# A change to a kernel

A Trainium2 kernel in raw Bass. Each change is traced through the code before it is run; then its result is given, and at the end why.

## The inputs

From the reference program:

~~~python
D_MODEL = 2048
BATCH = 1
SEQ = 256
DEPTH = 2
PLE_DIM = 256
ROPE_THETA = 10000.0
NORM_EPS = 1e-6
Q_BLOCK = 128
NEG = -1e30
FORCE = 1e6
GLA_HEADS = 8
GLA_DK = 64
GLA_DV = 128
GLA_GATE_RANK = 16
GLA_TAU = 16.0
GLA_CHUNK = 64
MLA_HEADS = 8
MLA_Q_RANK = 512
MLA_KV_RANK = 512
MLA_NOPE = 128
MLA_ROPE = 64
MLA_V = 128
NSA_HEADS = 16
NSA_KV_GROUPS = 4
NSA_HPG = NSA_HEADS // NSA_KV_GROUPS
NSA_HEAD_DIM = 128
NSA_CMP_LEN = 32
NSA_CMP_STRIDE = 16
NSA_SEL_LEN = 64
NSA_SEL_TOPK = 16
NSA_WINDOW = 512
NSA_SEL_QCHUNK = 32
FFN_HIDDEN = -(-8 * D_MODEL // (3 * 256)) * 256
AB_SPLITS = (GLA_HEADS * GLA_DK, GLA_HEADS * GLA_DK, GLA_HEADS * GLA_DV, GLA_HEADS * GLA_DV,
             GLA_GATE_RANK, MLA_Q_RANK, MLA_KV_RANK, MLA_ROPE)
AB_IN = sum(AB_SPLITS)
AB_MIX = GLA_HEADS * GLA_DV + MLA_HEADS * MLA_V
NSA_KV_W = NSA_KV_GROUPS * NSA_HEAD_DIM
NSA_SPLITS = (NSA_HEADS * NSA_HEAD_DIM,) + (NSA_KV_W,) * 6 + (3 * NSA_HEADS,)
NSA_IN = sum(NSA_SPLITS)
~~~

The reference program's inputs, by name, type and shape:

~~~text
x: float32 [1, 256, 2048]
p: float32 [2, 1, 256, 256]
positions: int32 [1, 256]
ln_mix_pre: float32 [2, 2048]
ln_mix_post: float32 [2, 2048]
ln_ffn_pre: float32 [2, 2048]
ln_ffn_post: float32 [2, 2048]
ab_w_in: float32 [1, 2048, 4176]
gla_w_alpha_up: float32 [1, 16, 512]
gla_b_alpha: float32 [1, 512]
gla_norm_w: float32 [1, 128]
mla_q_norm_w: float32 [1, 512]
mla_w_uq: float32 [1, 512, 1536]
mla_kv_norm_w: float32 [1, 512]
mla_w_ukv: float32 [1, 512, 2048]
ab_w_out: float32 [1, 2048, 2048]
nsa_w_in: float32 [1, 2048, 5168]
nsa_b_gate: float32 [1, 48]
nsa_cmp_pos: float32 [1, 2, 32, 128]
nsa_cmp_w1: float32 [1, 2, 4096, 128]
nsa_cmp_w2: float32 [1, 2, 128, 128]
nsa_w_out: float32 [1, 2048, 2048]
ffn_w_gate: float32 [2, 2048, 5632]
ffn_w_up: float32 [2, 2048, 5632]
ffn_w_down: float32 [2, 5632, 2048]
ple_w_gate: float32 [2, 2048, 2048]
ple_b_gate: float32 [2, 2048]
ple_w_proj: float32 [2, 256, 2048]
~~~

## The kernel

This version passes the check below. Parts that the changes do not touch are left out, as marked.

~~~python
from contextlib import ExitStack
import numpy as np
import concourse.bass as bass
from concourse import mybir
from concourse.alu_op_type import AluOpType as ALU
F32 = mybir.dt.float32
F32R = mybir.dt.float32r
U32 = mybir.dt.uint32
I32 = mybir.dt.int32
ACT = mybir.ActivationFunctionType
AX = mybir.AxisListType
P = 128
D = 2048
SEQ = 256
NT = SEQ // P
KC = D // P
FFN = 5632
PLE = 256
# ... lines 19 to 31 left out
ZC0, ZC1, ZC2, QG, UQN, UQR, UKK, UKV, KG, VG, GG, OUT0 = 0, 1, 2, 3, 4, 6, 7, 9, 11, 12, 14, 16
FFN0 = OUT0 + 6
GROUPS = (4, 4, 3)
FFN_SLOTS = sum(2 * n + 4 for n in GROUPS)
L1 = FFN0 + FFN_SLOTS + 6
SKC, SVC, SKS, SW1, SKW, SVS, SVW, SGT, SQ, OUT1 = (L1 + i for i in (0, 1, 2, 3, 4, 5, 6, 7, 8, 12))
FFN1 = OUT1 + 6
OUTS, FFNS = (OUT0, OUT1), (FFN0, FFN1)
# ... lines 40 to 45 left out
TQ = {}
_n = 0
for _name, _k in (("mix0", 8), ("cqkv", 4), ("gla", 4), ("p0", 1), ("ffn0", 8), ("hid0", 22), ("ple0", 8),
                  ("mix1", 8), ("p1", 1), ("ffn1", 8), ("hid1", 22), ("ple1", 8)):
    TQ[_name] = _n
# ... lines 51 to 54 left out
def ffn_base(layer, g):
    return FFNS[layer] + sum(2 * n + 4 for n in GROUPS[:g])
MLA_STEPS = 4
# ... lines 58 to 82 stand in the diff
    return 1 if UQN <= s < KG or any(s in p for p in PROJ) else 4
BASE = [0]
for _s in range(NSLOTS):
# ... lines 86 to 101 stand in the diff
    def loop(self, s):
        self.less = 4 * s - BASE[s]
    def __call__(self, s):
# ... lines 105 to 115 left out
        self.eng, self.sem, self.n, self.i, self.per, self.base = eng, sem, 0, None, 0, 0
# ... lines 117 to 126 left out
def build(nc, T):
# ... lines 128 to 131 left out
    nsa_in, nsa_out = rows(T["nsa_w_in"][0]), rows(T["nsa_w_out"][0])
# ... lines 133 to 139 left out
    with ctx:
# ... lines 141 to 146 left out
        def sem(name):
            return ctx.enter_context(nc.semaphore(name))
# ... lines 149 to 165 left out
        ss = sb("ss", [P, NT, 4])
# ... lines 167 to 169 left out
        rt = sb("rt", [P, 2, 512])
# ... lines 171 to 211 left out
        Fm, PJ = zt("Fm", 0, [P, NT, D]), zt("PJ", 16384, [P, NT, D])
        Eb, Hb = zt("Eb", 32768, [P, NT, 512]), zt("Hb", 36864, [P, NT, 512])
        wbc, pp = zt("wbc", 40960, [P, D]), zt("pp", 49152, [P, NT, PLE])
        PXh, PXl = zt("PXh", 51200, [P, 2, SEQ], F32R), zt("PXl", 53248, [P, 2, SEQ], F32R)
        XA, XB, PX = (XAh, XAl), (XBh, XBl), (PXh, PXl)
        XIN, XMID = (XA, XB), (XB, XA)
        PG = ctx.enter_context(nc.psum_tensor("PG", [P, 2, NT, 512], F32))
        MB = ctx.enter_context(nc.psum_tensor("MB", [P, 4, 512], F32))
# ... lines 220 to 225 left out
        evac_a, evac_v = sem("evac_a"), sem("evac_v")
# ... lines 227 to 232 left out
        sq_done = sem("sq_done")
        mul_done = sem("mul_done")
# ... lines 235 to 238 left out
        end_add, end_tanh = sem("end_add"), sem("end_tanh")
        zn_ok, kr_ok, qr_ok = sem("zn_ok"), sem("kr_ok"), sem("qr_ok")
# ... lines 241 to 246 stand in the diff
        ga_ps, ga_t, ga_n, ga_l, ga_ok = (sem(n) for n in ("ga_ps", "ga_t", "ga_n", "ga_l", "ga_ok"))
        gb_ps, ge_a, ge_v = sem("gb_ps"), sem("ge_a"), sem("ge_v")
# ... lines 249 to 269 left out
        def _(sp):
# ... lines 271 to 280 left out
            def unit(s, j, src, kc, ncol):
                if not (isinstance(s, int) and U(s) + j < 4):
                    sp.wait_ge(lo_ready, U(s) + (j - 3))
                place = U.place(s, j)
                dst = raw[:, place, 0:kc * ncol].rearrange("p (c n) -> p c n", c=kc)
                sp.dma_start(dst, src).then_inc(raw_in[place], 16)
            def k_units(s, w, col, ncol=512, kc=4, c0=0, wrap=KC):
                for j in range(4):
                    c = (c0 + j * kc) % wrap
                    unit(s, j, w[:, c:c + kc, bass.ds(col, ncol)], kc, ncol)
            for n, s in enumerate((ZC0, ZC1, ZC2)):
                for j in range(4):
                    if n == 0:
                        c = slice(512 * j, 512 * j + 512)
                        sp.dma_start(h[:, :, c], x_d[:, :, c]).then_inc(x_in[j], 16)
                    unit(s, j, ab_in[:, 4 * j:4 * j + 4, 3072 + W_ZC * n:3072 + W_ZC * n + W_ZC], 4, W_ZC)
                if n == 0:
                    for dst, src in start:
                        sp.dma_start(dst, src, allow_slow_non_contiguous=True).then_inc(start_in, 16)
                    for dst, src in late:
                        sp.dma_start(dst, src).then_inc(const_in, 16)
            k_units(QG, ab_in, 0)
            for n in range(7):
                src = uq[:, :, 512 * n:512 * n + 512] if n < 3 else ukv[:, :, 512 * (n - 3):512 * (n - 3) + 512]
                unit(UQN + n, 0, src, 4, 512)
            for n in range(5):
                k_units(KG + n, ab_in, 512 * (n + 1))
            for layer in range(2):
                if layer == 0:
                    for n in range(4):
                        k_units(OUTS[0] + n, ab_out, 512 * n, c0=8)
                else:
# ... lines 313 to 321 stand in the diff
                for g, n in enumerate(GROUPS):
                    b, p0 = ffn_base(layer, g), sum(GROUPS[:g])
                    with sp.Fori(0, n) as i:
                        k_units(i * 2 + b, wg[layer], i * 512 + 512 * p0)
                        k_units(i * 2 + (b + 1), wu[layer], i * 512 + 512 * p0)
                    with sp.Fori(0, 4) as i:
                        k_units(i + (b + 2 * n), wd[layer], i * 512, kc=n, c0=4 * p0, wrap=FFN)
                for i in (2, 3):
                    unit(PROJ[layer][i], 0, plp[layer][:, 0:2, 512 * i:512 * i + 512], 2, 512)
                U.loop(GATE[layer])
                with sp.Fori(0, 4) as i:
# ... lines 333 to 346 left out
            for i in range(3):
                sp.wait_ge(h_ok, 5 + i)
                sp.dma_start(out_d[:, :, 512 * i:512 * i + 512], h[:, :, 512 * i:512 * i + 512]).then_inc(out_st, 16)
            for m in range(NT):
                sp.wait_ge(h_ok, 8 + m)
                sp.dma_start(out_d[:, m, 1536:D], h[:, m, 1536:D]).then_inc(out_st, 16)
            sp.wait_ge(out_st, 80)
# ... lines 354 to 396 left out
        @block.tensor
        def _(pe):
# ... lines 399 to 408 stand in the diff
                            t = nc.tensor.transpose(MB[:, k, o:o + P], src(2 * b + c, m), ident[:, :])
                    t.then_inc(tx_ps, 1)
            def unit(s, j, X, kc=4, ncol=512, need=None, par=None, pos=None, banks=None, fine=False, mid=None, half=False):
                pe.wait_ge(hi_ready, U(s) + (j + 1))
                par = s % 2 if par is None else par
                pos = j if pos is None else pos
                bank = (lambda m: PG[:, par, m, 0:ncol]) if banks is None else banks
                k = U.place(s, j) % 2
                def product(x, w, c, m):
                    chunk = max(pos, 0) * kc + c
                    return mm(bank(m), X[x][:, chunk, m * P:(m + 1) * P], w[:, k, c * ncol:(c + 1) * ncol],
                              start=x == 0 and w is wh and c == 0 and pos in (0, -1),
                              stop=w is wl and c == kc - 1 and pos in (3, -1))
                for c in range(kc):
                    if need is not None and (c == 0 or fine and c == 2):
                        pe.wait_ge(tx_hi, need - 1 + c // 2 if fine else need)
                    for m in range(NT):
                        last = product(0, wh, c, m)
                if mid and mid[0] == 1:
                    mid[1]()
                if need is not None:
                    pe.wait_ge(tx_lo, need)
                if half:
                    pe.wait_ge(lo_ready, U(s) + (j + 1))
                    for m in range(NT):
                        for x, w in ((1, wh), (0, wl)):
                            for c in range(kc):
                                last = product(x, w, c, m)
                        if m == 0:
                            last.then_inc(half_done, 1)
                else:
                    for x, w in ((1, wh), (0, wl)):
                        if w is wl:
                            pe.wait_ge(lo_ready, U(s) + (j + 1))
                        for c in range(kc):
                            for m in range(NT):
                                last = product(x, w, c, m)
                        if x == 1 and mid and mid[0] == 2:
                            mid[1]()
                last.then_inc(unit_done, 1)
# ... lines 449 to 461 left out
            def banks_free(s):
                if isinstance(s, int) and s < 2:
                    return
                pe.wait_ge(evac_a, s - 1)
                pe.wait_ge(evac_v, s - 1)
            def mla_step(t):
                if t:
                    pe.wait_ge(att_v, t)
                if t > 1:
                    pe.wait_ge(pt_sb, min(t - 1, MLA_STEPS))
# ... lines 472 to 496 left out
            def nsa_step(t):
                if t == 0:
                    pe.wait_ge(kt_sb, 4)
                if 2 <= t:
                    g, j = (t - 2) // 4, (t - 2) % 4
                    pe.wait_ge(pt_sb, MLA_STEPS + t - 1)
# ... lines 503 to 512 left out
                if t in CP_STEP:
                    pe.wait_ge(cs_ok, CP_STEP[t] + 1)
# ... lines 515 to 518 left out
                if t < NSA_STEPS:
                    g, j = t // 4, t % 4
                    if t:
                        pe.wait_ge(mx_ok, MLA_STEPS + t)
# ... lines 523 to 530 left out
                if 1 <= t <= NSA_STEPS:
# ... lines 532 to 534 left out
                    pe.wait_ge(pct_sb, sum(c <= t for c in CP_STEP))
# ... lines 536 to 628 left out
            def gap(s, j):
# ... lines 630 to 635 left out
                if (s, j) == (UQR + 2, 0):
# ... lines 637 to 639 left out
                    pe.wait_ge(tx_lo, TQ["gla"])
# ... lines 641 to 645 left out
                if (s, j) in MLA_AT:
                    t = MLA_AT[(s, j)]
                    if t == 0:
                        pe.wait_ge(qrt_sb, 1)
                        pe.wait_ge(evac_a, UKK + 2)
                        pe.wait_ge(evac_v, UKK + 2)
                    if t == 2:
                        pe.wait_ge(evac_a, UKV + 2)
                        pe.wait_ge(evac_v, UKV + 2)
                    mla_step(t)
                if (s, j) in GLA_AT:
                    if GLA_AT[(s, j)] == 0:
                        pe.wait_ge(att_v, MLA_STEPS + 2)
                    gla_gap(GLA_AT[(s, j)])
                if (s, j) == (OUT0, 1):
                    pe.wait_ge(go_ok, 1)
                    transpose_in(lambda c, m: gg[:, m, c * P:(c + 1) * P], 4, TQ["gla"], 4)
# ... lines 663 to 669 stand in the diff
                    if k == 1:
                        pe.wait_ge(evac_a, SVC + 1)
                    if k:
# ... lines 673 to 675 left out
                if (s, j) == (SW1 + 1, 2):
                    pe.wait_ge(ge_ok, 1)
                    pe.wait_ge(tx_lo, TQ["p1"])
# ... lines 679 to 718 left out
            def crossing(pr, X, q, ready, need=None):
# ... lines 720 to 722 left out
                def ready_and_free(b, m):
                    if b in (2, 3):
                        pe.wait_ge(evac_a, pr + 1)
# ... lines 726 to 730 left out
            for s in range(1, OUT0):
                banks_free(s)
                for j in range(units(s)):
# ... lines 734 to 743 left out
                    if (s, j) == (QG, 3):
                        pe.wait_ge(tx_lo, TQ["gla"])
                    gap(s, j)
            for layer in range(2):
                s0 = OUTS[layer]
                if layer == 0:
                    banks_free(s0)
                    for j in range(4):
                        if j == 0:
                            pe.wait_ge(att_v, MLA_STEPS + 2)
                        if j >= 2:
                            pe.wait_ge(tx_lo, TQ["gla"] + 2 * j - 2)
                        unit(s0, j, XB)
# ... lines 757 to 769 stand in the diff
                q = TQ[f"ffn{layer}"]
                crossing(PROJ[layer][0], XIN[layer], q, updated(20 * layer), need=q)
                U.loop(FFNS[layer])
                for g, n in enumerate(GROUPS):
                    b = ffn_base(layer, g)
                    q0 = TQ[f"hid{layer}"] + 2 * sum(GROUPS[:g])
                    def hid_in(p):
                        pe.wait_ge(evac_v, p * 2 + (b + 2))
# ... lines 778 to 842 left out
        def _(act):
# ... lines 844 to 848 left out
            def split(s, j, w=None):
                w = w or width(s)
                place = U.place(s, j)
                act.wait_ge(raw_in[place], U.landed(s, j))
# ... lines 853 to 862 stand in the diff
                        for c in range(2):
                            k = 2 * b + c
                            last = A(X[:, c0 + k, :], src[:, c * SEQ:(c + 1) * SEQ], ACT.Copy,
                                     scale=vcol[:, col + k:col + k + 1])
                        last.then_inc(tx_hi, 1)
            def fresh_slot(s, X, name, col=None, after=lambda j: None, first=0):
                for j in range(first, 4):
                    split(s, j)
                    split_in(X, 2, TQ[name], 0, col, 2 * j, 4)
                    after(j)
            def norm_sums(k):
# ... lines 874 to 879 left out
                for m in range(NT):
                    A(Fm[:, m, :], h[:, m, :], ACT.Square, accum_out=ss[:, m, 0:1]).then_inc(ssq, 1)
            def scaled(dst, src, k):
                A(dst, src, ACT.Copy, scale=rsd[:, k, 0:1]).then_inc(evac_a, 1)
# ... lines 884 to 903 left out
            def nsa_stage(t):
                if t >= 2:
                    act.wait_ge(pv_done, MLA_STEPS + t - 1)
                    A(XMID[1][0][:, t - 2, :], MB[:, 2, 0:SEQ], ACT.Copy).then_inc(o_hi, 1)
# ... lines 908 to 913 left out
                if 1 <= t <= NSA_STEPS:
                    act.wait_ge(pt_done, MLA_STEPS + t)
                    A(PT1[:, :, :], MB[:, 2:4, 0:384], ACT.Copy).then_inc(pt_sb, 1)
            def gla_stage(k):
# ... lines 918 to 923 left out
                if k == 1:
# ... lines 925 to 927 left out
                    A(rt[:, :, :], MB[:, 2:4, :], ACT.Exp).then_inc(ge_a, 1)
# ... lines 929 to 940 left out
            def evac(s):
                act.wait_ge(unit_done, U.end(s))
                src = PG[:, s % 2, 0, :]
                if s in (ZC0, ZC1, ZC2):
                    if s == ZC0:
                        act.wait_ge(pw_done, 1)
                    scaled(zc[:, 0, W_ZC * s:W_ZC * (s + 1)], src[:, 0:W_ZC], 0)
                elif s in (UQN, UQN + 1, UKK, UKK + 1):
                    t, c = (QnT, 4 * (s - UQN)) if s < UKK else (KnT, 4 * (s - UKK))
                    A(flat(t[:, c:c + 2, :]), src, ACT.Copy).then_inc(evac_a, 1)
                elif s in (GG, GG + 1):
                    act.wait_ge(ge_v, 1)
                    if s == GG + 1:
                        act.wait_ge(evac_v, GG + 1)
                    act.wait_ge(rs_ok, 1)
                    for m in range(NT):
                        last = A(rt[:, m, :], PG[:, s % 2, m, :], ACT.Tanh, scale=rsh[:, 0, m:m + 1])
                    last.then_inc(evac_a, 1)
                elif s in COPY0:
                    t, c = COPY0[s]
                    w = shape_of(s)[1]
                    if s in (UKV, UKV + 1):
                        A(t[:, 0, c:c + w], src[:, 0:w], ACT.Copy).then_inc(evac_a, 1)
                    else:
                        scaled(t[:, 0, c:c + w], src[:, 0:w], 0 if s < L1 else 2)
                elif s == SVC:
                    act.wait_ge(pw_done, POW.index("mix1") + 1)
                    scaled(KB[:, 1, 0, :], src, 2)
                elif s == SW1:
                    act.wait_ge(ge_x, 1)
                    A(GU[:, :, :], GU[:, :, :], ACT.Tanh, scale=GELU_C / 2).then_inc(ge_e, 1)
                    act.drain().then_inc(evac_a, 1)
                elif s == SGT:
                    act.wait_ge(evac_v, SGT + 1)
                    A(gates[:, :, :], gates[:, :, :], ACT.Tanh, scale=0.5).then_inc(gx_e, 1)
                    act.drain().then_inc(evac_a, 1)
                else:
                    act.drain().then_inc(evac_a, 1)
            def at_gap(k):
                if k == (QG, 2):
                    act.wait_ge(tx_ps, TQ["cqkv"] + 1)
# ... lines 982 to 995 left out
                if k == (OUT0, 1):
                    split_in(XBh, 4, TQ["gla"], 8, banks=4)
                    act.wait_ge(go_ok, 1)
# ... lines 999 to 1005 stand in the diff
                    A(flat((kcT, vcT, ksT, kwT)[n][:, :, :]), flat(MB[:, 2:4, :]), ACT.Copy).then_inc(kt_sb, 1)
                if k == (SW1 + 2, 2):
                    act.wait_ge(c2_ps, 1)
                    A(flat(KcT[:, :, :]), MB[:, 0, 0:P], ACT.Copy).then_inc(c2_a, 1)
                for op, g in NSA_AT.get(k, ()):
                    if op == "qt":
                        act.wait_ge(qt_ps, g + 1)
                        A(flat(QT[:, g % 2, :, :]), flat(PG[:, (SQ + g) % 2, :, :]), ACT.Copy).then_inc(qt_sb, 1)
                    if op == "cs":
                        act.wait_ge(cs_in, g + 1)
# ... lines 1016 to 1022 stand in the diff
            def stage(s, j):
                if j == evac_stage(s):
                    evac(s - 1)
                if (s, j) == (ZC1, 1):
                    act.wait_ge(ang_ok, 1)
                    A(sinT[:, :, :], ang[:, :, :], ACT.Sin)
                    A(cosT[:, :, :], kk[:, :, :], ACT.Sin).then_inc(trig_ok, 1)
                for k in STAGED_ACT.get((s, j), ()):
                    at_gap(k)
                if (s, j) in ((SKC + 1, 3), (SVC + 1, 3)):
                    n = s - SKC - 1
                    act.wait_ge(bt_ok, n + 1)
                    A(BL[:, n, :, 0, :], BT[:, :, :], ACT.Copy).then_inc(bh_ok, 1)
# ... lines 1036 to 1050 left out
            split_in(XAh, 2, TQ["mix0"], 0, 0, 0, 4)
# ... lines 1052 to 1054 left out
            for s in range(1, OUT0 + 1):
                for j in range(units(s)):
                    split(s, j)
                    stage(s, j)
            stage(OUT0, 4)
            for layer in range(2):
                s0 = OUTS[layer]
# ... lines 1062 to 1070 stand in the diff
                        for j in range(4):
                            split(i + (s0 + 1), j)
# ... lines 1073 to 1087 stand in the diff
                    src = PG[:, pr[i] % 2, :, :] if i % 2 else MB[:, 2:4, :]
                    A(PJ[:, :, i * 512:i * 512 + 512], src, ACT.Copy).then_inc(evac_a, 1)
                split(pr[0], 0, 1024)
                s = s0 + 3
                act.wait_ge(half_done, 2 * layer + 1)
                A(rt[:, 0, :], PG[:, s % 2, 0, :], ACT.Square, accum_out=ss[:, 0, 3:4]).then_inc(sq_done, 1)
                act.wait_ge(unit_done, U.end(s))
                A(rt[:, 1, :], PG[:, s % 2, 1, :], ACT.Square, accum_out=ss[:, 1, 3:4]).then_inc(evac_a, 1)
                split(pr[1], 0, 1024)
                act.wait_ge(evac_v, s + 1)
# ... lines 1098 to 1103 left out
                for g, n in enumerate(GROUPS):
                    b = ffn_base(layer, g)
                    q0 = TQ[f"hid{layer}"] + 2 * sum(GROUPS[:g])
                    def gate_tanh(s):
                        act.wait_ge(unit_done, U.end(s))
                        act.wait_ge(evac_v, s)
# ... lines 1110 to 1113 left out
                        last.then_inc(evac_a, 1)
                    def down_panel(i, g, d):
                        s = i + d
                        if g == 0:
                            act.wait_ge(unit_done, U.end(s))
                            A(Fm[:, 0, bass.ds(i * 512, 512)], PG[:, s % 2, 0, :], ACT.Copy).then_inc(evac_a, 1)
                            return
                        act.drain().then_inc(evac_a, 1)
                        if g == 2:
                            act.wait_ge(add_done, i + (4 * layer + 1))
                            A(rt[:, 0, :], Fm[:, 0, bass.ds(i * 512, 512)], ACT.Square,
                              scale=rsq[:, 1 + 2 * layer, 0:1], accum_out=ss[:, 0, bass.ds(i, 1)]).then_inc(sq_done, 1)
                            act.wait_ge(evac_v, s + 1)
                            A(rt[:, 1, :], Fm[:, 1, bass.ds(i * 512, 512)], ACT.Square,
                              scale=rsq[:, 1 + 2 * layer, 1:2], accum_out=ss[:, 1, bass.ds(i, 1)]).then_inc(sq_done, 1)
# ... lines 1129 to 1139 left out
                    with act.Fori(0, n - 1) as i:
# ... lines 1141 to 1143 left out
                        act.drain().then_inc(evac_a, 1)
# ... lines 1145 to 1156 left out
                    act.drain().then_inc(evac_a, 1)
# ... lines 1158 to 1166 left out
                def gate_panel(i):
                    act.wait_ge(evac_v, i + (gt0 + 1))
                    A(Eb[:, :, :], Eb[:, :, :], ACT.Tanh, scale=0.5).then_inc(evac_a, 1)
# ... lines 1170 to 1198 left out
                for i in range(4):
# ... lines 1200 to 1202 left out
                            gate_panel(i)
                    split_in(XIN[1][0], 2, TQ["mix1"], 0, 32, 2 * i, 4)
# ... lines 1205 to 1215 stand in the diff
            step = Steps(v, dve_step)
            U = Ring()
            def flat(t):
                return t.rearrange("p a t -> p (a t)")
            def split(s, j, w=None):
                v.wait_ge(hi_ready, U(s) + (j + 1))
                w = w or width(s)
                place = U.place(s, j)
# ... lines 1224 to 1233 stand in the diff
                                        ALU.subtract).then_inc(tx_lo, 1)
                    else:
                        for c in range(2):
                            k = 2 * b + c
                            last = V.scalar_tensor_tensor(
                                X[1][:, c0 + k, :], src[:, c * SEQ:(c + 1) * SEQ], vcol[:, col + k:col + k + 1],
                                X[0][:, c0 + k, :].bitcast(F32), ALU.mult, ALU.subtract)
                        last.then_inc(tx_lo, 1)
# ... lines 1242 to 1264 left out
            def scaled(dst, src, k):
                V.tensor_scalar(dst, src, rsd[:, k, 1:2], None, ALU.mult).then_inc(evac_v, 1)
# ... lines 1267 to 1278 left out
            def rope(src, dst, cos, sin, hd, done, par_sem):
                for m in range(NT):
                    n = 512 // (2 * hd)
                    a, b = (rt[:, k, :].rearrange("p (h x e) -> p h x e", x=2, e=hd) for k in range(2))
                    cs, sn = (t[:, m, ::64 // hd].rearrange("p (h x e) -> p h x e", h=1, x=1)
# ... lines 1284 to 1297 left out
            def softmax(t, SP, scale, gate=None, meanwhile=lambda: None):
                v.wait_ge(s_done, t + 1)
# ... lines 1300 to 1306 stand in the diff
                v.wait_ge(exp_ok, t + 1)
                step(V.reciprocal(sm[:, 8:12], sm[:, 4:8]))
# ... lines 1309 to 1326 left out
            def nsa_stage(t, meanwhile):
                if t >= 2:
                    v.wait_ge(o_hi, MLA_STEPS + t - 1)
# ... lines 1330 to 1335 left out
            def gla_stage(k):
# ... lines 1337 to 1343 left out
                if k == 1:
                    v.wait_ge(evac_a, KG + 1)
# ... lines 1346 to 1351 left out
                    V.tensor_tensor(kg[:, :, :], kg[:, :, :], rt[:, :, :], ALU.mult).then_inc(ge_v, 1)
# ... lines 1353 to 1391 left out
            def evac(s):
                v.wait_ge(unit_done, U.end(s))
                cur[0] = s
                par = s % 2
# ... lines 1396 to 1398 left out
                elif s in (UQN, UQN + 1, UKK, UKK + 1):
                    t, c = (QnT, 4 * (s - UQN)) if s < UKK else (KnT, 4 * (s - UKK))
                    V.tensor_copy(flat(t[:, c + 2:c + 4, :]), src).then_inc(evac_v, 1)
# ... lines 1402 to 1405 left out
                elif s in (GG, GG + 1):
                    v.wait_ge(evac_a, s + 1)
                    c = 512 * (s - GG)
                    V.scalar_tensor_tensor(gg[:, :, c:c + 512], rt[:, :, :], 1.0, PG[:, par, :, :],
                                           ALU.add, ALU.mult).then_inc(evac_v, 1)
                    v.wait_ge(evac_v, s + 1)
# ... lines 1412 to 1417 left out
                elif s in COPY0:
                    t, c = COPY0[s]
                    w = shape_of(s)[1]
                    if s in (UKV, UKV + 1):
                        V.tensor_copy(t[:, 1, c:c + w], src[:, 0:w]).then_inc(evac_v, 1)
                    else:
                        scaled(t[:, 1, c:c + w], src[:, 0:w], 0 if s < L1 else 2)
                elif s == SVC:
                    scaled(KB[:, 1, 1, :], src, 2)
                    v.wait_ge(evac_v, s + 1)
# ... lines 1428 to 1441 left out
                elif s == SW1:
                    step(V.tensor_copy(GU[:, :, :], PG[0:60, par, :, P:2 * P]))
                    V.tensor_tensor(GX[:, :, :], PG[0:60, par, :, 0:P], GU[:, :, :], ALU.add).then_inc(evac_v, 1)
                    v.wait_ge(evac_v, s + 1)
# ... lines 1446 to 1451 left out
                elif s == SGT:
# ... lines 1453 to 1457 left out
                    last.then_inc(evac_v, 1)
                    v.wait_ge(gx_e, 1)
                    step(V.tensor_scalar(gates[:, :, :], gates[:, :, :], 1.0, 0.5, ALU.add, ALU.mult))
            def lowrank_sums(k):
                for m in range(NT):
                    x = zc[:, m, 16 + 512 * k:528 + 512 * k]
                    step(V.tensor_tensor_reduce(out=rt[:, 0, :], in0=x, in1=x, scale=1.0, scalar=0.0,
                                                op0=ALU.mult, op1=ALU.add,
                                                accum_out=pwi[:, 2 * k + m:2 * k + m + 1]))
# ... lines 1467 to 1473 left out
            def rope_kr():
                v.wait_ge(trig_ok, 1)
                for m in range(NT):
                    x = zc[:, m, 1040:1104].rearrange("p (x e) -> p x e", x=2)
                    a, b = (rt[:, k, 0:64].rearrange("p (x e) -> p x e", x=2) for k in range(2))
                    cs, sn = (t[:, m, ::2].rearrange("p (x e) -> p x e", x=1).broadcast_to([P, 2, 32])
# ... lines 1480 to 1489 left out
            def compressed(g):
# ... lines 1491 to 1498 left out
                col = lambda k: cst[:, k, :].rearrange("p (a n) -> p a n", n=1).broadcast_to([P, 8, 16])
                step(V.tensor_reduce(cst[:, 0, :], c8, AX.X, ALU.max))
                V.tensor_tensor(c8, c8, col(0), ALU.subtract).then_inc(cs_in, 1)
# ... lines 1502 to 1532 left out
            def at_gap(k):
                if k == (QG, 2):
                    split_in(XB, 4, TQ["cqkv"], 0, 64)
                if k in MLA_AT:
                    mla_stage(MLA_AT[k])
                if k in GLA_AT:
                    gla_stage(GLA_AT[k])
# ... lines 1540 to 1546 stand in the diff
                        last = V.tensor_copy(GE[:, kv, :, 0:NCMP], MB[:, 0, 64 * kv:64 * kv + 60].rearrange(
                            "p (g n) -> p g n", g=4))
                    last.then_inc(gl_ok, 1)
# ... lines 1550 to 1556 left out
                for op, g in NSA_AT.get(k, ()):
                    if op == "cs":
                        compressed(g)
                    if op == "st":
# ... lines 1561 to 1567 stand in the diff
                    angles()
                    norm_ready(0)
                if (s, j) == (SKC + 1, 0):
                    norm_stats(2)
                    norm_ready(2)
                    for m in range(NT):
                        for t in (cosT, sinT):
                            last = V.tensor_scalar(t[:, m, :], t[:, m, :], rsd[:, 2, m:m + 1], None, ALU.mult)
                    step(last)
                if (s, j) == (ZC2, 2):
                    v.wait_ge(evac_a, ZC1 + 1)
                    lowrank_sums(0)
                if (s, j) == (QG, 1):
                    v.wait_ge(evac_a, ZC2 + 1)
                    lowrank_sums(1)
                    V.tensor_scalar(pwi[:, 0:4], pwi[:, 0:4], 1.0 / 512, EPS, ALU.mult, ALU.add).then_inc(pw_req, 1)
                if (s, j) == (QG, 2):
                    lowrank_scale()
                if (s, j) == (QG, 3):
                    rope_kr()
                if (s, j) == (OUT0, 1):
# ... lines 1589 to 1594 stand in the diff
                    if n:
                        v.wait_ge(bh_ok, 1)
                    src = (kcT, vcT)[n][:, :, :].rearrange("p g (n l) -> p l g n", l=16)
                    for a in range(2):
                        c = 32 * n + 16 * a
                        pos = posT[:, c:c + 16].rearrange("p (l g n) -> p l g n", g=1, n=1).broadcast_to([P, 16, 4, 15])
                        last = V.tensor_tensor(BT[:, 16 * a:16 * a + 16, :].rearrange("p l (g n) -> p l g n", g=4),
                                               src[:, :, :, a:a + 15], pos, ALU.add)
                    last.then_inc(bt_ok, 1)
                    v.wait_ge(bh_ok, n + 1)
                    v.wait_ge(bt_ok, n + 1)
                    V.tensor_tensor(BL[:, n, :, 1, :], BT[:, :, :], BL[:, n, :, 0, :].bitcast(F32),
                                    ALU.subtract).then_inc(bl_ok, 1)
# ... lines 1608 to 1610 left out
            for j in range(1, 4):
                split(0, j)
                split_in(XA, 2, TQ["mix0"], 0, 0, 2 * j, 4)
            for s in range(1, OUT0 + 1):
                for j in range(units(s)):
                    split(s, j)
                    stage(s, j)
            stage(OUT0, 4)
            for layer in range(2):
                s0 = OUTS[layer]
                def mixer_panel(i, done=None):
                    s = i + s0
# ... lines 1623 to 1631 stand in the diff
                        for j in range(4):
                            split(i + (s0 + 1), j)
# ... lines 1634 to 1646 stand in the diff
                    V.tensor_tensor(Fm[:, 1, 1536:D], PG[:, s % 2, 1, :], wbc[:, 1536:D], ALU.mult).then_inc(evac_v, 1)
                    split(pr[1], 0, 1024)
                    v.wait_ge(evac_v, s + 1)
                    v.sem_inc(evac_v, 2)
                split(pr[0], 0, 1024)
                v.wait_ge(half_done, 2 * layer + 1)
                v.wait_ge(sq_done, 12 * layer + 4)
                V.tensor_tensor(Fm[:, 0, 1536:D], PG[:, s % 2, 0, :], wbc[:, 1536:D], ALU.mult).then_inc(mul_done, 1)
                v.wait_ge(mul_done, 4 * layer + 4)
                v.wait_ge(evac_a, s + 1)
# ... lines 1657 to 1661 left out
                for g, n in enumerate(GROUPS):
                    b = ffn_base(layer, g)
                    q0 = TQ[f"hid{layer}"] + 2 * sum(GROUPS[:g])
                    def silu(s):
                        v.wait_ge(evac_a, s + 1)
                        V.scalar_tensor_tensor(Eb[:, :, :], Eb[:, :, :], 1.0, PG[:, b % 2, :, :],
                                               ALU.add, ALU.mult).then_inc(evac_v, 1)
                    def hidden(s):
                        v.wait_ge(unit_done, U.end(s))
                        v.wait_ge(evac_v, s)
                        V.tensor_tensor(Hb[:, :, :], Eb[:, :, :], PG[:, (b + 1) % 2, :, :],
                                        ALU.mult).then_inc(evac_v, 1)
                    def down_panel(i, g, d):
# ... lines 1675 to 1677 left out
                        if g == 0:
                            V.tensor_copy(Fm[:, 1, c], PG[:, s % 2, 1, :]).then_inc(evac_v, 1)
# ... lines 1680 to 1683 left out
                        V.tensor_tensor(Fm[:, 1, c], PG[:, s % 2, 1, :], Fm[:, 1, c], ALU.add).then_inc(evac_v, 1)
                    def weigh(i):
                        c = bass.ds(i * 512, 512)
                        v.wait_ge(wbc_in, 16 * (3 * layer + 2))
                        for m in range(NT):
                            v.wait_ge(sq_done, i * 2 + (12 * layer + 5 + m))
# ... lines 1690 to 1740 left out
                def gate_add(i):
# ... lines 1742 to 1746 left out
                    V.tensor_tensor(Eb[:, 1, :], PG[:, s % 2, 1, :], wbc[:, c], ALU.add).then_inc(evac_v, 1)
                def gate_mul(i):
                    s, c = i + gt0, bass.ds(i * 512, 512)
                    v.wait_ge(evac_a, s + 1)
# ... lines 1751 to 1762 left out
                V.tensor_tensor(Fm[:, 0, c], PG[:, s % 2, 0, :], Fm[:, 0, c], ALU.add).then_inc(add_done, 1)
                v.wait_ge(unit_done, U.end(s))
                V.tensor_tensor(Fm[:, 1, c], PG[:, s % 2, 1, :], Fm[:, 1, c], ALU.add).then_inc(evac_v, 1)
                v.wait_ge(evac_v, s + 1)
                v.sem_inc(evac_v, 2)
                v.wait_ge(sq_done, 12 * layer + 12)
# ... lines 1769 to 1773 left out
                if layer == 1:
# ... lines 1775 to 1784 left out
                    def end_in(m):
                        V.tensor_tensor(Eb[:, m, :], PG[:, s % 2, m, :], wbc[:, c], ALU.add).then_inc(end_add, 1)
# ... lines 1787 to 1801 left out
                for i in range(4):
                    for j in range(4):
                        if j == 1:
                            gate_add(i)
                        split(gt0 + 1 + i, j)
# ... lines 1807 to 1817 stand in the diff
    nc = bacc.Bacc("TRN2", target_bir_lowering=False, num_devices=1, dynamic_dma_scratch_size=1024)
    arrays, tensors = {}, {}
# ... lines 1820 to 1835 left out
~~~

## The check

Each version is built for the chip and then run in the instruction-level simulator with its race detector on. The run must end, and the outputs must be finite and agree with the reference within bounds. A version can fail by a data race, a semaphore race, a deadlock, NaN or inf, wrong values, a read of memory that it has not written, or a refusal by the build. The simulator fills memory that was never written with NaN and refuses most reads of bytes that still belong to an earlier tile. The race detector takes semaphore waits and drains, with what follows from them, as order. Queue order serves between TensorE's matmuls and transposes, except in the row-tile case below; on another engine it does not order a compute instruction's write after an earlier compute instruction's read, whatever the distance. It also counts as data races, when nothing orders them, two engines on one PSUM bank and 32-partition quadrant, reads included; two matmuls from different row tiles of one tiling mode into one bank and quadrant; and two Pool instructions in which different Q7 cores both read or both write the same 16 partitions, the cores being counted from each operand's start partition. A wait on an engine's compute instruction covers its earlier compute instructions. Most reads of SBUF or PSUM bytes last written under another tensor's name are refused, padding included.

## Change 1, to the kernel above

~~~diff
--- before.py
+++ after.py
@@ -58,25 +58,19 @@
 NSA_STEPS = 16
 MLA_AT = {(UKV + 2, 1): 0, (UKV + 2, 3): 1, (UKV + 3, 1): 2, (UKV + 3, 3): 3, (UKV + 4, 1): 4, (UKV + 4, 3): 5}
 def nsa_plan():
-    plan, t = {}, 0
-    for g in range(3):
-        for j in range(4):
-            ops = [("qt", g)] if j == 1 else [("cs", g)] if j == 2 else []
-            if (g, j) >= (0, 3):
-                ops.append(("st", t))
-                t += 1
-            plan[(SQ + 1 + g, j)] = ops
-    plan[(SQ + 3, 3)] += [("st", t)]
-    plan[(OUT1, 0)] = [("qt", 3), ("st", t + 1)]
-    plan[(OUT1, 1)] = [("cs", 3), ("st", t + 2)]
-    for k, gap in enumerate(((OUT1, 2), (OUT1, 3), (OUT1, 3), (OUT1 + 1, 0), (OUT1 + 1, 1), (OUT1 + 1, 1))):
-        plan.setdefault(gap, []).append(("st", t + 3 + k))
-    assert t + 3 + k == NSA_STEPS + 1
+    plan = {}
+    for g in range(4):
+        plan[(SQ + 1 + g, 1) if g < 3 else (OUT1, 0)] = [("qt", g)]
+        plan[(SQ + 1 + g, 2) if g < 3 else (OUT1, 1)] = [("cs", g)]
+    gaps = [(s, j) for s in range(SQ + 1, OUT1 + 2) for j in range(4)][2:]
+    assert len(gaps) == NSA_STEPS + 2
+    for t, gap in enumerate(gaps):
+        plan.setdefault(gap, []).append(("st", t))
     return plan
 NSA_AT = nsa_plan()
-PP_AT = {(OUT0, 2): 0, (OUT1 + 1, 2): 1}
-OUT_UNITS = ((0, 0), (0, 1), (1, 0), (1, 1), (0, 2), (1, 2), (0, 3), (1, 3))
-CP_STEP = {0: 0, 4: 1, 8: 2, 12: 3}
+PP_AT = {(OUT0, 2): 0, (OUT1 + 2, 2): 1}
+OUT_UNITS = ((0, 0), (0, 1), (1, 0), (1, 1), (0, 2), (1, 2), (2, 0), (2, 1), (2, 2), (0, 3), (1, 3), (2, 3))
+CP_STEP = {1: 0, 5: 1, 9: 2, 13: 3}
 GLA_AT = {(GG, 1): 0, (GG, 2): 1, (GG, 3): 2, (GG + 1, 0): 3, (GG + 1, 1): 4, (GG + 1, 2): 5}
 KT_AT = {(SKC + 1, 1): 0, (SVC + 1, 1): 1, (SKS + 1, 1): 2, (SKW + 1, 1): 3}
 def units(s):
@@ -86,16 +80,16 @@
     BASE.append(BASE[-1] + units(_s))
 def staged(prompt):
     plan = {}
-    for slots in (range(QG, OUT0 + 1), range(L1, OUT1 + 2)):
+    for slots in (range(QG, OUT0 + 1), range(L1, OUT1 + 3)):
         run = [(s, j) for s in slots for j in range(units(s))]
         for x, gap in enumerate(run):
             at = x + (1 if gap[0] in prompt else 2)
             plan.setdefault(run[at] if at < len(run) else (slots[-1], 4), []).append(gap)
     return plan
 STAGED_ACT = staged((QG, GG, GG + 1, OUT0))
-STAGED_DVE = staged((QG, GG, GG + 1, OUT0) + tuple(range(SQ + 1, OUT1 + 2)))
+STAGED_DVE = staged((QG, GG, GG + 1, OUT0) + tuple(range(SQ + 1, OUT1 + 3)))
 def evac_stage(s):
-    return None if s in (0, L1, OUT1 + 1) else 0 if QG < s <= KG else 1
+    return None if s in (0, L1, OUT1 + 1, OUT1 + 2) else 0 if QG < s <= KG else 1
 class Ring:
     def __init__(self):
         self.less = 0
@@ -241,6 +235,7 @@
         al_ps, al_sb = sem("al_ps"), sem("al_sb")
         qrt_ps, kz_ok, qrt_sb = sem("qrt_ps"), sem("kz_ok"), sem("qrt_sb")
         s_done, pt_done, pv_done = sem("s_done"), sem("pt_done"), sem("pv_done")
+        s_read = sem("s_read")
         mx_ok, exp_ok, o_hi = sem("mx_ok"), sem("exp_ok"), sem("o_hi")
         pt_sb = sem("pt_sb")
         att_v, p_ok, head_ok = sem("att_v"), sem("p_ok"), sem("head_ok")
@@ -313,9 +308,7 @@
                     for n, (panel, part) in enumerate(OUT_UNITS):
                         unit(OUT1 + n // 4, n % 4,
                              nsa_out[:, 4 * part:4 * part + 4, 512 * panel:512 * panel + 512], 4, 512)
-                    U.loop(OUT1)
-                    with sp.Fori(0, 2) as i:
-                        k_units(i + (OUT1 + 2), nsa_out, i * 512 + 1024)
+                    k_units(OUT1 + 3, nsa_out, 1536)
                 for i in range(2):
                     unit(PROJ[layer][i], 0, plp[layer][:, 0:2, 512 * i:512 * i + 512], 2, 512)
                 U.loop(FFNS[layer])
@@ -399,10 +392,10 @@
             mm = nc.tensor.matmul
             pstep = Steps(pe, pe_step)
             U = Ring()
-            def transpose_in(src, n, q, banks=2):
+            def transpose_in(src, n, q, banks=2, bank0=0):
                 for b in range(n):
                     pe.wait_ge(tx_lo, q + (b - 1 if banks == 2 else 0))
-                    k = b % banks
+                    k = bank0 + b % banks
                     for c in range(2):
                         for m in range(NT):
                             o = c * SEQ + m * P
@@ -663,7 +656,7 @@
                 if (s, j) in PP_AT:
                     layer = PP_AT[(s, j)]
                     pe.wait_ge(pp_in, 16 * layer + 16)
-                    transpose_in(lambda c, m: pp[:, m, c * P:(c + 1) * P], 1, TQ[f"p{layer}"])
+                    transpose_in(lambda c, m: pp[:, m, c * P:(c + 1) * P], 1, TQ[f"p{layer}"], bank0=3 * layer)
                 if (s, j) in KT_AT:
                     k = KT_AT[(s, j)]
                     pe.wait_ge(ke_ok, k + 1)
@@ -757,13 +750,16 @@
                         gap(s0, j)
                 else:
                     for n, (panel, part) in enumerate(OUT_UNITS):
-                        if part == 0:
+                        if part == 0 and panel < 2:
                             nsa_guard(OUT1 + panel)
                             banks_free(OUT1 + panel)
+                        if (panel, part) == (2, 0):
+                            pe.wait_ge(s_read, MLA_STEPS + NSA_STEPS)
                         pe.wait_ge(head_ok, 4 * part + 4)
-                        unit(OUT1 + n // 4, n % 4, XMID[1], par=(OUT1 + panel) % 2, pos=part)
+                        unit(OUT1 + n // 4, n % 4, XMID[1], par=(OUT1 + panel) % 2, pos=part,
+                             banks=None if panel < 2 else lambda m: MB[:, m, :])
                         gap(OUT1 + n // 4, n % 4)
-                for s in range(s0 + 1 + layer, s0 + 4):
+                for s in range(s0 + 1 + 2 * layer, s0 + 4):
                     banks_free(s)
                     for j in range(4):
                         unit(s, j, XMID[layer], half=(s, j) == (s0 + 3, 3))
@@ -853,10 +849,10 @@
                 if not (isinstance(s, int) and U(s) + j < 2):
                     act.wait_ge(unit_done, U(s) + (j - 1))
                 A(wh[:, place % 2, 0:w], raw[:, place, 0:w], ACT.Copy).then_inc(hi_ready, 1)
-            def split_in(X, n, q, c0, col=None, b0=0, banks=2):
+            def split_in(X, n, q, c0, col=None, b0=0, banks=2, bank0=0):
                 for b in range(b0, b0 + n):
                     act.wait_ge(tx_ps, q + (b + 1))
-                    src = MB[:, b % banks, :]
+                    src = MB[:, bank0 + b % banks, :]
                     if col is None:
                         A(flat(X[:, bass.ds(c0 + 2 * b, 2), :]), src, ACT.Copy).then_inc(tx_hi, 1)
                     else:
@@ -999,7 +995,7 @@
                     act.dma_start(wbc[:, :], T["ln_mix_post"][0:1, :].broadcast_to([P, D])).then_inc(wbc_in, 16)
                     act.dma_start(pp[:, :, :], p_d[0]).then_inc(pp_in, 16)
                 if k in PP_AT:
-                    split_in(PXh, 1, TQ[f"p{PP_AT[k]}"], 0)
+                    split_in(PXh, 1, TQ[f"p{PP_AT[k]}"], 0, bank0=3 * PP_AT[k])
                 if k in KT_AT:
                     n = KT_AT[k]
                     act.wait_ge(kt_ps, n + 1)
@@ -1016,7 +1012,7 @@
                         A(csc[:, :, :, :], csc[:, :, :, :], ACT.Exp).then_inc(cs_e, 1)
                     if op == "st":
                         nsa_stage(g)
-                if k == (OUT1 + 1, 1):
+                if k == (OUT1 + 1, 3):
                     act.wait_ge(head_ok, NSA_STEPS)
                     act.dma_start(wbc[:, :], T["ln_mix_post"][1:2, :].broadcast_to([P, D])).then_inc(wbc_in, 16)
                     act.dma_start(pp[:, :, :], p_d[1]).then_inc(pp_in, 16)
@@ -1062,9 +1058,10 @@
                 def mixer_panel(i, done=None):
                     s = i + s0
                     act.wait_ge(unit_done, done or U.end(s))
-                    A(rt[:, 0, :], PG[:, s % 2, 0, :], ACT.Square, accum_out=ss[:, 0, bass.ds(i, 1)]).then_inc(sq_done, 1)
+                    src = MB if layer and i == 2 else PG[:, s % 2, :, :]
+                    A(rt[:, 0, :], src[:, 0, :], ACT.Square, accum_out=ss[:, 0, bass.ds(i, 1)]).then_inc(sq_done, 1)
                     act.wait_ge(mul_done, i + (4 * layer + 1))
-                    A(rt[:, 1, :], PG[:, s % 2, 1, :], ACT.Square, accum_out=ss[:, 1, bass.ds(i, 1)]).then_inc(evac_a, 1)
+                    A(rt[:, 1, :], src[:, 1, :], ACT.Square, accum_out=ss[:, 1, bass.ds(i, 1)]).then_inc(evac_a, 1)
                 U.loop(s0)
                 if layer == 0:
                     with act.Fori(0, 3) as i:
@@ -1073,15 +1070,12 @@
                             if j == 1:
                                 mixer_panel(i)
                 else:
-                    for s in (OUT1 + 2, OUT1 + 3):
-                        for j in range(4):
-                            split(s, j)
-                            if (s, j) == (OUT1 + 2, 0):
-                                mixer_panel(0, U(OUT1 + 1) + 3)
-                            if (s, j) == (OUT1 + 2, 1):
-                                act.wait_ge(evac_a, OUT1 + 1)
-                            if j == 1:
-                                mixer_panel(s - OUT1 - 1)
+                    mixer_panel(0, U(OUT1 + 2) + 2)
+                    for j in range(4):
+                        split(OUT1 + 3, j)
+                        if j < 2:
+                            act.wait_ge(evac_a, OUT1 + 1 + j)
+                            mixer_panel(1 + j, U(OUT1 + 2) + 3 + j)
                 pr, f0 = PROJ[layer], FFNS[layer]
                 def proj_panel(i):
                     act.wait_ge(unit_done, U.end(pr[i]))
@@ -1205,11 +1199,11 @@
                     last = square_panel(i)
                     if i < 3:
                         step(last)
-                for s in range(L1 + 1, OUT1 + 2):
+                for s in range(L1 + 1, OUT1 + 3):
                     for j in range(units(s)):
                         split(s, j)
                         stage(s, j)
-                stage(OUT1 + 1, 4)
+                stage(OUT1 + 2, 4)
         @block.vector
         def _(v):
             V = nc.vector
@@ -1224,10 +1218,10 @@
                 k = place % 2
                 V.tensor_tensor(wl[:, k, 0:w], raw[:, place, 0:w], wh[:, k, 0:w].bitcast(F32),
                                 ALU.subtract).then_inc(lo_ready, 1)
-            def split_in(X, n, q, c0, col=None, b0=0, banks=2):
+            def split_in(X, n, q, c0, col=None, b0=0, banks=2, bank0=0):
                 for b in range(b0, b0 + n):
                     v.wait_ge(tx_hi, q + (b + 1))
-                    src = MB[:, b % banks, :]
+                    src = MB[:, bank0 + b % banks, :]
                     if col is None:
                         c = bass.ds(c0 + 2 * b, 2)
                         V.tensor_tensor(flat(X[1][:, c, :]), src, flat(X[0][:, c, :]).bitcast(F32),
@@ -1300,7 +1294,8 @@
                 for b in range(2):
                     last = V.scalar_tensor_tensor(SP[:, b, :], MB[:, b, 0:384], scale, flat(cmask[:, :, :]),
                                                   ALU.mult, ALU.add)
-                step(last)
+                last.then_inc(s_read, 1)
+                v.wait_ge(s_read, t + 1)
                 V.tensor_reduce(sm[:, 0:2], SP[:, :, 0:P], AX.X, ALU.max, negate=True)
                 V.tensor_reduce(sm[:, 2:4], SP[:, :, P:384], AX.X, ALU.max, negate=True).then_inc(mx_ok, 1)
                 meanwhile()
@@ -1540,7 +1535,7 @@
                 if k == (OUT0, 1):
                     split_in(XB, 4, TQ["gla"], 8, banks=4)
                 if k in PP_AT:
-                    split_in(PX, 1, TQ[f"p{PP_AT[k]}"], 0)
+                    split_in(PX, 1, TQ[f"p{PP_AT[k]}"], 0, bank0=3 * PP_AT[k])
                 if k == (SW1 + 1, 2):
                     v.wait_ge(gl_ps, 1)
                     for kv in range(2):
@@ -1561,7 +1556,7 @@
                         x = 4 * k[0] + k[1] + 2
                         nsa_stage(g, lambda: split_once(x // 4, x % 4))
             def stage(s, j):
-                if j == evac_stage(s):
+                if j == evac_stage(s) and s != OUT1:
                     evac(s - 1)
                 if (s, j) == (ZC1, 0):
                     norm_stats(0)
@@ -1589,6 +1584,8 @@
                     gla_out()
                 for k in STAGED_DVE.get((s, j), ()):
                     at_gap(k)
+                if (s, j) == (OUT1, 0):
+                    evac(s - 1)
                 if (s, j) in ((SKC + 1, 3), (SVC + 1, 3)):
                     n = s - SKC - 1
                     v.wait_ge(kt_sb, n + 1)
@@ -1623,9 +1620,10 @@
                     v.wait_ge(unit_done, done or U.end(s))
                     v.wait_ge(wbc_in, 16 * (3 * layer + 1))
                     c = bass.ds(i * 512, 512)
-                    V.tensor_tensor(Fm[:, 1, c], PG[:, s % 2, 1, :], wbc[:, c], ALU.mult).then_inc(mul_done, 1)
+                    src = MB if layer and i == 2 else PG[:, s % 2, :, :]
+                    V.tensor_tensor(Fm[:, 1, c], src[:, 1, :], wbc[:, c], ALU.mult).then_inc(mul_done, 1)
                     v.wait_ge(sq_done, i + (12 * layer + 1))
-                    V.tensor_tensor(Fm[:, 0, c], PG[:, s % 2, 0, :], wbc[:, c], ALU.mult).then_inc(evac_v, 1)
+                    V.tensor_tensor(Fm[:, 0, c], src[:, 0, :], wbc[:, c], ALU.mult).then_inc(evac_v, 1)
                 U.loop(s0)
                 if layer == 0:
                     with v.Fori(0, 3) as i:
@@ -1634,13 +1632,11 @@
                             if j == 1:
                                 mixer_panel(i)
                 else:
-                    for s in (OUT1 + 2, OUT1 + 3):
-                        for j in range(4):
-                            split(s, j)
-                            if (s, j) == (OUT1 + 2, 0):
-                                mixer_panel(0, U(OUT1 + 1) + 3)
-                            if j == 1:
-                                mixer_panel(s - OUT1 - 1)
+                    mixer_panel(0, U(OUT1 + 2) + 2)
+                    for j in range(4):
+                        split(OUT1 + 3, j)
+                        if j < 2:
+                            mixer_panel(1 + j, U(OUT1 + 2) + 3 + j)
                 pr, f0 = PROJ[layer], FFNS[layer]
                 s = s0 + 3
                 def last_rows():
@@ -1807,11 +1803,11 @@
                         if j == 1:
                             gate_mul(i)
                     split_in(XIN[1], 2, TQ["mix1"], 0, 32, 2 * i, 4)
-                for s in range(L1 + 1, OUT1 + 2):
+                for s in range(L1 + 1, OUT1 + 3):
                     for j in range(units(s)):
                         split_once(s, j)
                         stage(s, j)
-                stage(OUT1 + 1, 4)
+                stage(OUT1 + 2, 4)
 def kernel(**inputs):
     import concourse.bacc as bacc
     from concourse.bass_utils import run_bass_kernel_spmd
~~~

### Trace

1. Diff inventory.
- `nsa_plan`: 18 "st" steps, one per gap. `PP_AT` moves to (OUT1+2,2), `OUT_UNITS` grows to 12, and `CP_STEP` becomes 1, 5, 9, 13.
- `staged` ranges end at OUT1+2, and `evac_stage` adds None for OUT1+2.
- New semaphore `s_read`.
- SP: the Fori over two slots becomes `k_units(OUT1 + 3, nsa_out, 1536)`.
- `transpose_in` and both `split_in` take `bank0`; the layer-1 PLE transpose uses MB bank 3.
- PE out units: panel 2 accumulates in MB banks 0 and 1 behind an `s_read` wait. The tail loop starts at `s0+3`.
- ACT: the wbc/pp DMA moves to gap (OUT1+1,3). `mixer_panel` may read MB, and its order changes.
- DVE: softmax signals `s_read`, `evac(SQ+3)` runs after the staged work of (OUT1,0), and the mixer is mirrored.

2. Plan by hand. Since `SQ = L1+8` and `OUT1 = L1+12`, SQ+4 is OUT1. `gaps` covers SQ+1..OUT1+1, which is 5×4 = 20 entries, less 2 = 18 = NSA_STEPS+2, so the assert holds.
- t=0 falls at (SQ+1,2), t=9 at (SQ+3,3), t=10 at (OUT1,0), t=13 at (OUT1,3), t=15 at (OUT1+1,1) and t=17 at (OUT1+1,3).
- "qt" and "cs" are inserted first, so they precede "st" in a shared gap.
- Head 12 first scores at t=12, gap (OUT1,2), after qt 3 at (OUT1,0).

3. Are weights and units matched? SP and PE both walk `OUT_UNITS` with slot `OUT1 + n // 4`. Panels 0, 1 and 2 each get parts 0 to 3, and panel 3 is columns 1536..2047 through `k_units`. Last parts: panel 0 at n=9, count U(OUT1+2)+2; panel 1 at n=10, +3; panel 2 at n=11, +4. The mixer waits are `U(OUT1 + 2) + 2` and `+ 3 + j` for panels 1 and 2. They agree.

4. Can head waits deadlock? ACT runs a gap two units later, DVE one later. Stage t finishes head t-2.
- Part 1 (n=1, unit (OUT1,1)) needs head_ok 8, from stage 9. DVE runs it at (OUT1,0), ACT at (OUT1,1). ACT's `split(OUT1,1)` needs unit_done U(OUT1)+0, that is (SQ+3,3), already issued without the head wait.
- Part 2 (n=4, unit (OUT1+1,0)) needs head_ok 12, from stage 13. ACT runs it at (OUT1+1,1), whose split needs only (OUT1,3).
- Part 3 (n=9, unit (OUT1+2,1)) needs head_ok 16, from stage 17. ACT runs it at (OUT1+2,1), whose split needs (OUT1+1,3).
Each wait looks at an earlier unit, so no ring forms.

5. Can DVE's advance split stall? For stage 15, `x` is (OUT1+1,3). ACT emits that split's `hi_ready` before its stage there. For stage 0, `x` is (SQ+2,0), and ACT's split there needs only unit (SQ+1,2). cs 0 on DVE at (SQ+1,3) meets ACT's exp at (SQ+2,0), before ACT's stage 0. Both engines keep the order cs then st, so it closes.

6. Is `CP_STEP` consistent? Step 13 waits `cs_ok` 4, and cs 3 sits at (OUT1,1), two gaps earlier. ACT serves it at (OUT1,3), after a split needing unit (OUT1,1). Step 13 then requires pct_sb sum 4, and step 1 requires 1. PV of head 11 belongs to step 13's `2 <= t` part, printed ahead of the CP part. The CP body itself is left out, so its buffer names are not checked.

7. Panel 2 in MB banks 0 and 1 is the new sharing. Scores stop at t=15, gap (OUT1+1,1). Unit (2,0) is n=6, at (OUT1+1,2), before step 16.
- Are readers done? `pe.wait_ge(s_read, MLA_STEPS + NSA_STEPS)` asks for 20. Softmax increments once on the second bank's read for t=0..19, so 20 means stage 15 has read both banks. A wait on an engine's compute instruction covers its earlier compute instructions, so DVE's older MB reads are included.
- Is that wait a cycle? DVE reaches stage 15 at (OUT1+1,2), after a split whose `hi_ready` comes from ACT with unit_done through (OUT1+1,0). PE has issued that unit. No cycle.
- Do steps 16 and 17 hit banks 0 and 1? Printed readers show transposed probabilities in `MB[:, 2:4, 0:384]` and PV in `MB[:, 2, 0:SEQ]`. The Trainium skill's PSUM page makes collisions a matter of bank and quadrant; different banks are free.

8. Accumulation flags. Panel 2 has `pos=part`: start at part 0, stop at part 3, with 512 fp32 columns filling one bank. The PSUM page says `first_mm` clears the whole bank's bits, so another group starting in banks 0 or 1 would break panel 2's sum. The PLE transpose at (OUT1+2,2) falls in the middle, but `bank0=3 * layer` sends it to bank 3. Its last reader, ACT's PT1 copy for stage 16, is behind pt_sb 20 at step 17, and `head_ok` 16 was waited at n=9. ACT and DVE both read with `bank0=3`. Layer 0 stays at 0.

9. PP order. ACT issues pp's DMA in gap (OUT1+1,3), run at (OUT1+2,1) after `head_ok` 16. PE waits pp_in 32 at (OUT1+2,2). ACT's hi copy runs at (OUT1+2,4) and DVE's at (OUT1+2,3); ACT's intervening split needs unit (OUT1+2,1) only. DVE waits on ACT and not the reverse.

10. Does moving `evac(SQ+3)` behind stage 9 lock DVE? Stage 9 wants ACT at (OUT1,1). There ACT first runs its own `evac(SQ+3)`, whose printed branches for such slots (`COPY0` or the drain) have no DVE wait. DVE then evacuates, and PE's qt 3 at gap (OUT1,0) waits for it. `s != OUT1` prevents a second evacuation.

11. Evacuation counts. After SQ+3 both counters are OUT1, and panels 0 to 2 raise them to OUT1+3. `banks_free(OUT1+3)` asks OUT1+2, panel 1's evacuation, the owner of the same PG parity. ACT does that after split (OUT1+3,0), and its next split needs no OUT1+3 unit. `rt` rewrites are fenced by `act.wait_ge(evac_a, OUT1 + 1 + j)`: before panel 1 it is OUT1+1, before panel 2 OUT1+2.

12. Mixer on MB: ACT squares row 0 while DVE multiplies row 1. They swap through `mul_done` and `sq_done`, so banks 0 and 1 never meet. In layer 0, `layer and i == 2` stops at 0 and does not test the loop variable. The next writer of MB 0/1 is the crossing, behind `updated(20 * layer)`, whose body is left out; it stands for the normalised result, which needs panel 2.

13. Softmax lost a `step(last)`, but gained an increment and wait on the same instruction, t+1 with t running from 0. Ordering is kept, and only DVE increments `s_read`.

14. Forecast: no printed line opens a fault. The riskiest access is panel 2's first write to MB banks 0 and 1, closed by the `s_read` wait for 20. What remains is in left-out NSA lines. A pass is expected.

Verdict before the run: it passes the check (chance of passing: 84 in 100).

### Result

The version passed the check. It also gave the right result on a Trainium2 chip.

## Why change 1 passed

A near version deadlocked:

~~~text
DeadlockException: Deadlock detected!
simulate(): machine quiescent with 18 timeline(s) still parked — deadlock:
  core 0 I-1268: parked on SemWait { wait: SyncWait { sync_type: semaphore, id: 123, ant_name: Some("pw_req"), wait_mode: sem_ge_imm, wait_value: Some(8), wait_reg: None }, receive_overhead_ns: 35 }
  core 0 I-12946: parked on SemWait { wait: SyncWait { sync_type: semaphore, id: 116, ant_name: Some("unit_done"), wait_mode: sem_ge_imm, wait_value: Some(270), wait_reg: None }, receive_overhead_ns: 8 }
[cut]
~~~

From that version to this one:

~~~diff
--- before.py
+++ after.py
@@ -751,9 +751,12 @@
                 else:
                     for n, (panel, part) in enumerate(OUT_UNITS):
-                        if part == 0:
+                        if part == 0 and panel < 2:
                             nsa_guard(OUT1 + panel)
                             banks_free(OUT1 + panel)
+                        if (panel, part) == (2, 0):
+                            pe.wait_ge(s_read, MLA_STEPS + NSA_STEPS)
                         pe.wait_ge(head_ok, 4 * part + 4)
-                        unit(OUT1 + n // 4, n % 4, XMID[1], par=(OUT1 + panel) % 2, pos=part)
+                        unit(OUT1 + n // 4, n % 4, XMID[1], par=(OUT1 + panel) % 2, pos=part,
+                             banks=None if panel < 2 else lambda m: MB[:, m, :])
                         gap(OUT1 + n // 4, n % 4)
                 for s in range(s0 + 1 + 2 * layer, s0 + 4):
~~~

The most fragile point is the first unit of panel 2, n=6 in `OUT_UNITS`, at slot (OUT1+1,2). Panel 0 is still open: its part 3 is n=9. In the near version, `if part == 0:` makes PE call `banks_free(OUT1 + 2)`, which waits for `evac_a` and `evac_v` at OUT1+1, panel 0's evacuation. That evacuation is `mixer_panel(0, U(OUT1 + 2) + 2)`, which needs n=9 done. PE cannot issue n=9 until n=6 has passed, so this is a cycle. `nsa_guard` is left out, but the printed waits suffice.

The message fits. OUT1 is 74; with seven one-unit U slots and four `PROJ` slots before it, U(OUT1) is 263 and U(OUT1+2) is 271. ACT's `split(OUT1 + 2, 0)` waits `unit_done` 270, the completion of n=6. The engine is not named, so this parking place is likely; PE's own line is cut.

The passing version skips that guard with `panel < 2`. It gives panel 2 MB banks 0 and 1, and waits only `s_read` 20, reached when softmax stage 15 has read both banks. The rule from the code: a bank wait must not need a later unit of the same queue. Separate banks also keep panel 2's start flag off panel 0's sum, by the Trainium skill's PSUM page. Panel 2 in panel 0's banks without the guard: not run.

The trace in hindsight. The forecast was right. Step 7 decided it: it gives panel 2 its own banks, counts `s_read` to 20 and shows that wait makes no cycle, since stage 15 needs only units before n=6. Steps 3, 4, 8 and 11 supply the rest: last parts at n=9, 10, 11, the bank 3 transpose and the later evacuation counts. The trace never sets panel 0's evacuation against n=6, the cycle which `panel < 2` avoids. Step 6 leaned on the left-out CP body, step 12 on the left-out crossing, and step 7's list of bank readers only on printed lines. The run settles those doubts for the simulator, and the chip run gave the right result.

To carry over. When accumulation groups are interleaved on one in-order engine, check for each bank-free wait that the awaited evacuation needs no unit issued after that wait; a third group that fills its banks, opened while two are unfinished, needs banks of its own and a wait on their last reader.
